# A change to a kernel

A Trainium2 kernel in Tile for eight cores. Each change is traced through the code before it is run; then its result is given, and at the end why.

## The inputs

From the reference program:

~~~python
D_MODEL = 1024
BATCH = 1
SEQ = 1024
DEPTH = 1
N_Q_HEADS = 8
N_KV_HEADS = 2
HEAD_DIM = 64
Q_GROUP = N_Q_HEADS // N_KV_HEADS
ATTN_WIDTH = N_Q_HEADS * HEAD_DIM
KV_WIDTH = N_KV_HEADS * HEAD_DIM
WINDOW = 128
BLOCK = 128
N_BUCKETS = 32
MAX_DISTANCE = 128
NEG_INF = -1e30
SSM_WIDTH = D_MODEL // 2
SSM_GROUP = 16
SSM_GROUPS = SSM_WIDTH // SSM_GROUP
SSM_STATE = 64
DT_MIN = 1e-3
DT_MAX = 1e-1
N_BRANCHES = 2
D_FF = 4 * D_MODEL
IN_WIDTH = ATTN_WIDTH + 2 * KV_WIDTH + SSM_WIDTH + N_BRANCHES * D_MODEL
SPLITS = (ATTN_WIDTH, ATTN_WIDTH + KV_WIDTH, ATTN_WIDTH + 2 * KV_WIDTH,
          ATTN_WIDTH + 2 * KV_WIDTH + SSM_WIDTH, ATTN_WIDTH + 2 * KV_WIDTH + SSM_WIDTH + D_MODEL)
RMS_EPS = 1e-6
kernel_name = "hybrid_swa_sink_s5_gated_block"
_drawn_inputs = setup_float32
def setup_float32(seed: int = 0) -> dict:
    key = jax.random.key(0)
    ks = jax.random.split(key, 24)
    f32 = jnp.float32
    nrm = lambda k, shape, scale: jax.random.normal(k, shape, f32) * scale
    n_idx = jnp.arange(SSM_STATE, dtype=f32)
    return {
        "x": jax.random.normal(ks[0], (BATCH, SEQ, D_MODEL), f32),
        "norm_mix_pre": 1.0 + nrm(ks[1], (DEPTH, D_MODEL), 0.05),
        "norm_mix_post": 1.0 + nrm(ks[2], (DEPTH, D_MODEL), 0.05),
        "norm_mlp_pre": 1.0 + nrm(ks[3], (DEPTH, D_MODEL), 0.05),
        "norm_mlp_post": 1.0 + nrm(ks[4], (DEPTH, D_MODEL), 0.05),
        "w_in": nrm(ks[5], (DEPTH, D_MODEL, IN_WIDTH), D_MODEL ** -0.5),
        "rel_bias": nrm(ks[6], (N_BUCKETS, N_Q_HEADS), 0.5),
        "sinks": nrm(ks[7], (DEPTH, N_Q_HEADS), 0.5),
        "lam_re": -0.5 + nrm(ks[8], (DEPTH, SSM_GROUPS, SSM_STATE), 0.02),
        "lam_im": math.pi * n_idx + nrm(ks[9], (DEPTH, SSM_GROUPS, SSM_STATE), 0.02),
        "log_dt": jax.random.uniform(ks[10], (DEPTH, SSM_GROUPS), f32,
                                     math.log(DT_MIN), math.log(DT_MAX)),
        "b_re": nrm(ks[11], (DEPTH, SSM_GROUPS, SSM_STATE, SSM_GROUP), SSM_GROUP ** -0.5),
        "b_im": nrm(ks[12], (DEPTH, SSM_GROUPS, SSM_STATE, SSM_GROUP), SSM_GROUP ** -0.5),
        "c_re": nrm(ks[13], (DEPTH, SSM_GROUPS, SSM_GROUP, SSM_STATE), SSM_STATE ** -0.5),
        "c_im": nrm(ks[14], (DEPTH, SSM_GROUPS, SSM_GROUP, SSM_STATE), SSM_STATE ** -0.5),
        "d_skip": nrm(ks[15], (DEPTH, SSM_WIDTH), 1.0),
        "w_glu": nrm(ks[16], (DEPTH, SSM_WIDTH, SSM_WIDTH), SSM_WIDTH ** -0.5),
        "w_attn_branch": nrm(ks[17], (DEPTH, ATTN_WIDTH, D_MODEL), ATTN_WIDTH ** -0.5),
        "w_ssm_branch": nrm(ks[18], (DEPTH, SSM_WIDTH, D_MODEL), SSM_WIDTH ** -0.5),
        "w_out": nrm(ks[19], (DEPTH, D_MODEL, D_MODEL), D_MODEL ** -0.5),
        "w_ff_in": nrm(ks[20], (DEPTH, D_MODEL, D_FF), D_MODEL ** -0.5),
        "w_ff_out": nrm(ks[21], (DEPTH, D_FF, D_MODEL), D_FF ** -0.5),
    }
def setup_float32(seed=0):
    import zlib
    import numpy as np
    out = dict(_drawn_inputs(seed))
    spreads = {}
    factors = {'sinks': 23.348, 'lam_re': 64.0, 'b_re': 2.729, 'b_im': 2.8, 'c_re': 2.741, 'c_im': 2.772}
    for name, (base, spread) in spreads.items():
        noise = np.random.default_rng([zlib.crc32(name.encode()), seed]).standard_normal(out[name].shape)
        drawn = base * np.exp(spread * noise) if base else spread * noise
        out[name] = __import__('jax').numpy.asarray(drawn.astype(out[name].dtype))
    for name, factor in factors.items():
        out[name] = (out[name] * factor).astype(out[name].dtype)
    return out
def setup_inputs():
    return {k: jnp.asarray(v).astype(jnp.bfloat16) for k, v in setup_float32(0).items()}
~~~

## The kernel

This version passes the check below. Parts that the changes do not touch are left out, as marked.

~~~python
import math
import numpy as np
import concourse.bass as bass
from concourse import mybir
from concourse.kernels.custom_comms import mesh
from concourse import libnrt
F32 = mybir.dt.float32
BF = mybir.dt.bfloat16
ACT = mybir.ActivationFunctionType
ALU = mybir.AluOpType
AX = mybir.AxisListType
GROUPS = [list(range(8))]
ALL = ("core_a", "core_b", "hbm")
EPS = 1e-6
NA = 34
NJ = NA + 2
NK = NJ + 128
MAGIC = 12582912.0
TAGS = {
    "oall0": "wu", "oall1": "wq", "fb": "wg0",
    "wo0": "cw1_w0", "wo1": "cw1_w1", "wo2": "cv1_w0", "wo3": "cv1_w1",
    "cv2_w0": "cv1_w0", "cv2_w1": "cv1_w1", "cw2_w0": "cw1_w0", "cw2_w1": "cw1_w1",
    "ang": "wf1", "rnd": "wf2", "o2": "bias", "trig": "wf1b",
    "x1b": "wb", "h2": "gs", "ob": "wa", "tg2": "x_halo", "zT": "x_halo", "gw": "pr",
    "h2a0": "wu", "h2a1": "wq", "fa0": "ma", "fa1": "x_halo",
}
H2A, FT, FR = ("wu", "wq"), ("wu", "wq"), ("wab", "wsb")
def input_shard_spec():
    return {
        "x": (None, ALL, None), "w_ff_in": (None, None, ALL), "w_ff_out": (None, ALL, None),
        "lam_re": (None, ALL, None), "lam_im": (None, ALL, None), "log_dt": (None, ALL), "d_skip": (None, ALL),
        "b_re": (None, ALL, None, None), "b_im": (None, ALL, None, None),
        "c_re": (None, ALL, None, None), "c_im": (None, ALL, None, None),
    }
def _bf16(a):
    import ml_dtypes
    return np.asarray(a, np.float32).astype(ml_dtypes.bfloat16)
def _consts():
    ident = np.eye(128, dtype=np.float32)
# ... lines 40 to 69 left out
def kernel(tc, ins, outs):
# ... lines 71 to 78 left out
    x1_d = nc.dram_tensor("x1_rows", [128, 1024], BF)
    vec_d = nc.dram_tensor("bias_vec", [8, 384], BF)
    NODE = libnrt.TRN2_NUM_CORES_PER_NODE
    place = {a.logical: a.pa for a in (libnrt.ArmIdentity(k, n=NODE) for k in range(NODE))}
    def engines(src, dst):
        return libnrt.get_dma_mask_from_physical(src.phys, dst.phys)
    SYNC = mybir.DependencyInfo(mybir.DependencyClass.Sync, mybir.DependencyReason.DATA)
    import contextlib
    with contextlib.ExitStack() as st:
        cp = st.enter_context(tc.sbuf_pool(name="cp", bufs=1))
        early = contextlib.ExitStack()
        ps_m = early.enter_context(tc.psum_pool(name="ps_m", bufs=8))
        def bank(name, dt=F32, pool=None):
            return (pool or ps_m).tile([128, 512 if dt == F32 else 1024], dt, name=name, tag="ps")
        def T(shape, dt, name):
            return cp.tile(shape, dt, name=name, tag=TAGS.get(name, name))
        def half(tags, name):
            r = []
            for i, tg in enumerate(tags):
                t = cp.tile([128, 2, 2, 8, 128], BF, name=f"{name}{i}", tag=TAGS.get(tg, tg))
                r += [t[:, 0], t[:, 1]]
            return r
        V, G, S, P = nc.vector, nc.gpsimd, nc.scalar, nc.tensor
        ET = mybir.EngineType
        st.enter_context(tc.manual_schedule(engines={ET.PE, ET.DVE, ET.Activation, ET.SP, ET.Pool}))
        x_own = T([128, 1024], BF, "x_own")
        ident = T([128, 128], BF, "ident")
# ... lines 106 to 109 left out
        ldt = T([128, 4], BF, "ldt")
# ... lines 111 to 126 left out
        pid = nc.scalar.partition_id()
        halo = T([128, 1], BF, "halo")
        nc.scalar.dma_start(out=halo[:], in_=halo_d[bass.ds(pid, 1)].squeeze(0))
        S.preload_act_table_set("natural_log_exp_and_others")
        wu = T([128, 8, 512], BF, "wu")
        wkv = T([128, 8, 256], BF, "wkv")
        wq = T([128, 8, 512], BF, "wq")
        wg = [T([128, 8, 512], BF, f"wg{i}") for i in range(2)]
# ... lines 135 to 138 left out
        wsb = T([128, 4, 1024], BF, "wsb")
        win = ins["w_in"][0]
        chain = []
        def wload(out, in_):
            i = nc.sync.dma_start(out=out, in_=in_)
            if len(chain) >= 4:
                tc.add_manual_dep(i.ins, chain[-4].name, SYNC, reason="order of loads")
            chain.append(i.ins)
        def wcols(out, src, c0, n, parts):
            for a in range(parts):
                k = 8 // parts
                wload(out[:, a * k:(a + 1) * k, :],
                      src[a * k * 128:(a + 1) * k * 128, c0:c0 + n].rearrange("(k p) c -> p k c", p=128))
# ... lines 152 to 154 left out
        def wcol(out, src, c0, n, a, parts):
            k = 8 // parts
            wload(out[:, a * k:(a + 1) * k, :],
                  src[a * k * 128:(a + 1) * k * 128, c0:c0 + n].rearrange("(k p) c -> p k c", p=128))
        def load_b(t, n, h):
            nc.sync.dma_start(out=t[64 * h:64 * h + 64], in_=ins[n][0].rearrange("g p c -> p g c"))
# ... lines 161 to 175 left out
        wcol(wq, win, 0, 512, 2, 4)
        def tt(eng, out, a, b, op):
            return eng.tensor_tensor(out, a, b, op)
        fl = lambda a: a.rearrange("p g k -> p (g k)")
        epst = T([128, 1], F32, "epst")
        lnhalf = T([128, 1], F32, "lnhalf")
        ones = T([128, 128], F32, "ones")
        wz = T([128, 512], BF, "wz")
        V.memset(wz[:], 0.0)
        def warm(n):
            wmp = bank("wmp")
            for _ in range(n):
                P.matmul(wmp[:], wz[:, 0:128], wz[:], start=True, stop=True)
# ... lines 189 to 196 left out
        G.tensor_copy(zt[:, :, 48:64], ident[:].rearrange("p (t c) -> p t c", t=8))
        V.memset(epst[:], EPS)
        V.memset(ones[:], 1.0)
        V.memset(lnhalf[:], math.log(0.5))
        V.memset(relb[32:33, :], 1.0)
        kv = [T([128, 256], BF, f"kv{i}") for i in range(2)]
        V.memset(kv[0][:], 0.0)
        Bpad = T([128, 4, 15, 16], BF, "Bpad")
        Epad = T([128, 4, 16, 16], BF, "Epad")
        Rt = T([128, 4, 128], F32, "Rt")
        gc = T([128, 4, 128], BF, "gc")
        gg = T([128, 4, 128], BF, "gg")
        for ap in (Bpad[:], Epad[:, :, 0:7, :], Rt[:, :, 0:1], gc[:, :, 0:1], gg[:, :, 0:1]):
            V.memset(ap, 0.0)
        junk = T([128, 1024], BF, "junk")
        dt = T([128, 4], F32, "dt")
        ss = T([128, 1], F32, "rs_ss")
        rs = T([128, 1], F32, "rs")
        S.activation(dt[:], ldt[:], ACT.Exp)
        S.activation(junk[:], x_own[:], ACT.Square, accum_out=ss[:])
        ptp = bank("ptp")
        P.matmul(ptp[:, 0:8], p_in[:], ident[0:8, 0:8], start=True, stop=True)
        gtp = bank("gtp")
        P.matmul(gtp[:, 0:8], g_in[:], ident[0:8, 0:8], start=True, stop=True)
        pt = T([128, 8], F32, "pt")
        gpre = T([128, 8], F32, "gpre")
        glate = T([128, 20], F32, "glate")
        gmix, gmlp, gpost, dcol = gpre[:], glate[:, 0:8], glate[:, 8:16], glate[:, 16:20]
        li, lr = pt[:, 0:4], pt[:, 4:8]
        lrdt = T([128, 4], F32, "lrdt")
        phi = T([128, 4], F32, "phi")
        tw = T([128, 4], F32, "tw")
        marg = T([128, 4, NA], F32, "marg")
        mag = T([128, 4, NA], F32, "mag")
        V.tensor_copy(pt[:], ptp[:, 0:8])
        tt(V, phi[:], li, dt[:], ALU.mult)
        tt(V, lrdt[:], lr, dt[:], ALU.mult)
        V.tensor_scalar(phi[:], phi[:], 1.0 / (2 * math.pi), None, ALU.mult)
        V.tensor_copy(gpre[:], gtp[:, 0:8])
        V.tensor_scalar(tw[:], phi[:], MAGIC, MAGIC, ALU.add, ALU.subtract)
        tt(V, marg[:], mo[:, 0, 0:NA].unsqueeze(1).to_broadcast([128, 4, NA]),
           lrdt[:].unsqueeze(2).to_broadcast([128, 4, NA]), ALU.mult)
        tt(V, phi[:], phi[:], tw[:], ALU.subtract)
        hT = T([128, 8, 128], BF, "hT")
        tp = bank("hT_tp", BF)
        for k in range(8):
            P.transpose(tp[:, 128 * k:128 * k + 128], x_own[:, 128 * k:128 * k + 128], ident[:])
        warm(2)
        for q in range(2):
            tt(V, hT[:, 4 * q:4 * q + 4, :], tp[:, 512 * q:512 * q + 512].rearrange("p (k t) -> p k t", k=4),
               gmix[:, 4 * q:4 * q + 4].unsqueeze(2).to_broadcast([128, 4, 128]), ALU.mult)
        S.activation(rs[:], ss[:], ACT.Ln, bias=epst[:], scale=1.0 / 1024)
        S.activation(rs[:], rs[:], ACT.Exp, scale=-0.5)
        S.activation(mag[:], marg[:], ACT.Exp)
        S.preload_act_table(ACT.Sin)
        drs = T([128, 128], F32, "drs")
        V.tensor_scalar(drs[:], ident[:], rs[:], None, ALU.mult)
        rsb = T([128, 128], F32, "rsb")
        trig = T([128, 4, NJ], F32, "trig")
        CS = T([128, 2, 4, 128], F32, "CS")
        ang = T([128, 4, NK], F32, "ang")
        rnd = T([128, 4, NK], F32, "rnd")
        Ct, St = CS[:, 0], CS[:, 1]
        TWO_PI = 2 * math.pi * (1 - 1e-6)
# ... lines 261 to 263 left out
        tt(V, ang[:, :, 0:NJ], ang[:, :, 0:NJ], rnd[:, :, 0:NJ], ALU.subtract)
        S.activation(trig[:], ang[:, :, 0:NJ], ACT.Sin, scale=TWO_PI)
        xT = T([128, 8, 128], BF, "xT")
        S.copy(xT[:].rearrange("p k t -> p (k t)"), tp[:])
        rbp = bank("rbp")
        up = [bank(f"up{g}") for g in range(4)]
        for k in range(8):
            for g in range(4):
                P.matmul(up[g][:, 0:128], wu[:, k].rearrange("p (c m) -> p m c", m=4)[:, g], hT[:, k, :], start=(k == 0), stop=(k == 7))
            if k == 5:
                P.matmul(rbp[:, 0:128], ones[:], drs[:], start=True, stop=True)
# ... lines 275 to 280 left out
        V.tensor_copy(rsb[:], rbp[:, 0:128])
        a8, r8 = ang[:, :, NJ:NK], rnd[:, :, NJ:NK]
        for g in range(4):
            G.tensor_scalar(a8[:, g], mo[:, 0, NJ:NK], phi[:, g:g + 1], None, ALU.mult)
        G.tensor_scalar(r8[:, 0:2], a8[:, 0:2], MAGIC, MAGIC, ALU.add, ALU.subtract)
        u_own = T([128, 4, 8, 16], BF, "u_own")
        for g in range(4):
            tt(V, u_own[:, g], up[g][:, 0:128].rearrange("p (k s) -> p s k", s=8),
               rsb[:].rearrange("p (k s) -> p s k", s=8), ALU.mult)
        uT = T([64, 8, 128], BF, "uT")
        xch = contextlib.ExitStack()
        cu = xch.enter_context(tc.collective(replica_groups=GROUPS, shared_outs=[uT[:], kv[0][:]], sems=2))
        inc = cu.remote_dma_broadcast_einops(uT[:], u_own[:].rearrange("p g s k -> p g (s k)"), remote_sem=cu.sems[0],
                                             rearrange="R (S c) g t -> S (g c) R t", sizes=dict(c=16))
        cu.wait_inc(cu.sems[0], inc, acquire=[uT[:]])
        G.tensor_scalar(r8[:, 2:4], a8[:, 2:4], MAGIC, MAGIC, ALU.add, ALU.subtract)
        tt(G, a8, a8, r8, ALU.subtract)
# ... lines 298 to 302 left out
        cT = T([128, 2, 4, 16], F32, "cT")
        S.copy(cT[:].rearrange("p a g c -> p (a g c)"), ctp[:, 0:128])
        S.activation(Ct, a8, ACT.Sin, scale=TWO_PI / 2)
        S.activation(Ct, Ct, ACT.Square)
        S.activation(St, a8, ACT.Sin, scale=TWO_PI)
        pw = T([128, 4, NA], F32, "pw")
        tt(V, pw[:], trig[:, :, 0:NA], mag[:], ALU.mult)
        glp_ = bank("glate")
        P.matmul(glp_[:, 0:16], gl_in[:], ident[0:16, 0:16], start=True, stop=True)
        P.matmul(glp_[:, 16:20], d_in[:], ident[0:4, 0:4], start=True, stop=True)
        kp1 = bank("kp1")
        for k in range(8):
            P.matmul(kp1[:, 0:256], hT[:, k, :], wkv[:, k, :], start=(k == 0), stop=(k == 7))
        vp_ = bank("biasvec")
        P.matmul(vp_[0:8, 0:384], relb[:], oh[:], start=True, stop=True)
        bvec = T([8, 384], BF, "bvec")
        bias = T([128, 8, 256], BF, "bias")
# ... lines 320 to 331 left out
        A1, A2, Q1, Q2 = pw[:, :, 0:8], pw[:, :, 8:16], pw[:, :, 16:25], pw[:, :, 25:34]
        F1 = T([128, 4, 8], F32, "F1")
        F2 = T([128, 4, 8], F32, "F2")
# ... lines 335 to 342 left out
        def cmul(eng, out, X1, Y1, X2, Y2, op, n, name):
            bx = lambda a: a.unsqueeze(3).to_broadcast([128, 4, n, 16])
            by = lambda a: a.unsqueeze(2).to_broadcast([128, 4, n, 16])
            w0 = T([128, 4, n, 16], F32, name + "_w0")
            w1 = T([128, 4, n, 16], F32, name + "_w1")
            tt(eng, w0[:], bx(X1), by(Y1), ALU.mult)
            tt(eng, w1[:], bx(X2), by(Y2), ALU.mult)
            tt(eng, out, w0[:], w1[:], op)
        BR, BI = bt[0][:], bt[1][:]
        V1 = T([128, 4, 8, 16], BF, "V1")
        V2 = T([128, 4, 8, 16], BF, "V2")
        W2 = T([128, 4, 8, 16], BF, "W2")
        cmul(G, Epad[:, :, 7:16, :], Q1, cT[:, 0], Q2, cT[:, 1], ALU.add, 9, "cw1")
        G.tensor_copy(Rt[:, :, 1:128], mag[:, :, 24:25].to_broadcast([128, 4, 127]))
        cmul(G, W2[:], Q2[:, :, 1:9], cT[:, 0], Q1[:, :, 1:9], cT[:, 1], ALU.subtract, 8, "cw2")
        V.tensor_copy(glate[:], glp_[:, 0:20])
        cmul(V, V1[:], F1[:], BR, F2[:], BI, ALU.add, 8, "cv1")
        V.tensor_copy(Bpad[:, :, 7, :], V1[:, :, 7, :])
        wgr = T([128, 4, 512], BF, "wgr")
        own_rows = lambda n, g: ins[n][0].rearrange("(r g c) o -> g r c o", g=4, c=16)[g]
# ... lines 363 to 367 left out
        for a in range(2):
            wload(wab[64 * a:64 * a + 64], ins["w_attn_branch"][0][256 * a:256 * a + 256].rearrange("(j d) c -> d j c", d=64))
        rs8 = T([128, 1], F32, "rs8")
        V.tensor_scalar(rs8[:], rs[:], 0.125, None, ALU.mult)
        dg = T([128, 4, 128], BF, "dg")
        U = T([128, 4, 128], BF, "U")
        for gh in range(2):
# ... lines 375 to 381 left out
            S.copy(U[:, 2 * gh:2 * gh + 2, :].rearrange("p g k -> p (g k)"), Up[:, 0:256])
        qp = bank("qp")
        def query(ks):
            for k in ks:
                P.matmul(qp[:], hT[:, k, :], wq[:, k, :], start=(k == 0), stop=(k == 7))
        vp = bank("vp", BF)
        Vt = []
        def vtrans(i, v):
            for g in range(4):
                P.transpose(vp[:, 512 * i + 128 * g:512 * i + 128 * g + 128], v[:, g].rearrange("p s c -> p (s c)"), ident[:])
            vt = T([128, 4, 128], BF, f"Vt{i}")
            S.copy(fl(vt[:]), vp[:, 512 * i:512 * i + 512])
            Vt.append(vt)
        def vmul(i):
            vv = bank(f"v{i}p")
            for g in range(4):
                P.matmul(vv[:, 128 * g:128 * g + 128], Vt[i][:, g, :], U[:, g, :], start=True, stop=True)
            return vv
        query(range(3))
        vtrans(0, V1)
        S.activation(kv[1][:], kp1[:, 0:256], ACT.Copy, scale=rs[:])
        S.copy(bvec[:], vp_[0:8, 0:384])
        nc.scalar.dma_start(out=vec_d[:, :], in_=bvec[:])
        for arm in tc.SwitchCoreId([ET.Pool], n=NODE):
            rank = arm.logical % 8
            if rank < 7:
                nxt = place[arm.logical + 1]
                cu.remote_dma(kv[0][:], kv[1][:], remote_sem=cu.sems[1], pid=nxt.pnc, routing_id=nxt.rid,
                              dma_engine_mask=engines(arm.pa, nxt))
            if rank > 0:
                cu.wait_inc(cu.sems[1], bin(engines(place[arm.logical - 1], arm.pa)).count("1"), acquire=[kv[0][:]])
        xch.close()
        cmul(V, V2[:], F1[:], BI, F2[:], BR, ALU.subtract, 8, "cv2")
        V.tensor_scalar(Ct, Ct, -2.0, 1.0, ALU.mult, ALU.add)
        query(range(3, 4))
        v1p = vmul(0)
        query(range(4, 6))
        vtrans(1, V2)
        for g in range(4):
            S.activation(dg[:, g, :], ident[:], ACT.Copy, scale=dcol[:, g:g + 1])
        S.preload_act_table(ACT.Gelu_apprx_tanh)
        query(range(6, 8))
        v2p = vmul(1)
        nc.sync.dma_start(out=bias[:], in_=bass.AP(vec_d, 0, [[1, 128], [384, 8], [1, 256]]))
        for g in range(4):
            wload(wgr[:, g], own_rows("w_glu", g))
        wcols(wg[1], win, 1280 + 512, 512, 4)
        for a in range(4):
            wload(wsb[:, a, :], own_rows("w_ssm_branch", a))
        wcols(wg[2], win, 1280 + 1024, 512, 4)
        wcols(wg[3], win, 1280 + 1536, 512, 4)
# ... lines 433 to 452 left out
        hTs = T([128, 8, 128], BF, "hTs")
        for h in range(2):
            c = slice(64 * h, 64 * h + 64)
            V.scalar_tensor_tensor(hTs[:, :, c], hT[:, :, c], 0.5, rsb[:, c].unsqueeze(1).to_broadcast([128, 8, 64]), ALU.mult, ALU.mult)
        V.tensor_scalar(bias[:, :, 0:128], bias[:, :, 0:128], halo[:], None, ALU.add)
        q_sb = T([128, 4, 2, 64], BF, "q_sb")
        S.activation(q_sb[:], qp[:].rearrange("p (a j d) -> p j a d", a=2, j=4), ACT.Copy, scale=rs8[:])
        warm(1)
        yp = bank("yp")
        z = T([128, 4, 128], BF, "z")
        for g in range(4):
# ... lines 464 to 466 left out
            P.matmul(o, W2[:, g].rearrange("p s c -> p (s c)"), gg[:, g, :], start=False, stop=True)
        S.activation(fl(z[:]), yp[:], ACT.Gelu_apprx_tanh)
        hs = lambda h: slice(64 * h, 64 * h + 64)
        gt = T([128, 2, 2, 512], BF, "gt")
        def gate(gp, i, h):
            for m in range(4):
                ch = 4 * (i % 2) + m
                for k in range(8):
                    P.matmul(gp[:, 64 * ch:64 * ch + 64], wg[i][:, k, 128 * m:128 * m + 128], hTs[:, k, hs(h)], start=(k == 0), stop=(k == 7))
        def gate_t(i, h, gp):
            S.activation(gt[:, i, h, :], gp[:], ACT.Tanh)
        zp = [bank("zp0"), bank("zp1")]
        qkp = bank("qkp", BF)
        gaA = bank("gaA")
        gaB = bank("gaB")
        gate(gaA, 0, 0)
# ... lines 483 to 510 left out
        gate(gaB, 0, 1)
# ... lines 512 to 527 left out
        def exps(n):
            for h in (2 * n, 2 * n + 1):
                S.activation(pr[:, h % 4, h // 4, :], sp[n][:, 256 * (h % 2):256 * (h % 2) + 256], ACT.Exp, bias=nm[:, h:h + 1], accum_out=sums[:, h:h + 1])
        def normalise(a):
            c = slice(4 * a, 4 * a + 4)
            tt(V, es[:, c], sinks[:, c], nm[:, c], ALU.add)
            S.activation(es[:, c], es[:, c], ACT.Exp)
            tt(V, sums[:, c], sums[:, c], es[:, c], ALU.add)
            V.reciprocal(sums[:, c], sums[:, c])
            for j in range(4):
                h = j + 4 * a
                V.tensor_scalar(pr[:, j, a, :], pr[:, j, a, :], sums[:, h:h + 1], None, ALU.mult)
# ... lines 540 to 558 left out
        def ssm_branch(h):
            yb = bank(f"ys{h}")
            for ch in range(8):
                for g in range(4):
                    P.matmul(yb[:, 64 * ch:64 * ch + 64], wsb[:, g, 128 * ch:128 * ch + 128], z2[:, g, hs(h)], start=(g == 0), stop=(g == 3))
            return yb
        def ssm_gate(h, yb):
            V.scalar_tensor_tensor(mg[:, h, :], gt[:, 1, h, :], 1.0, yb[:], ALU.add, ALU.mult)
        ysA = ssm_branch(0)
        gsA = bank("gsA")
# ... lines 569 to 581 left out
        def attn_branch(h):
            yb = bank(f"ya{h}")
            for ch in range(8):
                for j in range(4):
                    P.matmul(yb[:, 64 * ch:64 * ch + 64], wab[:, j, 128 * ch:128 * ch + 128], aT[:, h, j, :], start=(j == 0), stop=(j == 3))
            return yb
        def merge(h, yb):
            for q in range(2):
                c = slice(256 * q, 256 * q + 256)
                V.scalar_tensor_tensor(ma[:, h, c], gt[:, 0, h, c], 1.0, yb[:, c], ALU.add, ALU.mult)
                tt(V, mg[:, h, c], mg[:, h, c], ma[:, h, c], ALU.add)
        gsB = bank("gsB")
# ... lines 594 to 614 left out
        wf2 = T([128, 4, 1024], BF, "wf2")
# ... lines 616 to 629 left out
        def w_out(h, kh):
            if kh == 0:
                wop[h] = bank(f"wop{h}")
            for ch in range(8):
                for k in range(4 * kh, 4 * kh + 4):
                    P.matmul(wop[h][:, 64 * ch:64 * ch + 64], wo[k // 2][:, k % 2, 128 * ch:128 * ch + 128], mg[:, h, 64 * k:64 * k + 64],
                             start=(k == 0 and ch == 0), stop=(k == 7 and ch == 7))
            if kh == 1:
                for q in range(2):
                    S.activation(sqv[:, h, 4 * q:4 * q + 4, :].rearrange("p k t -> p (k t)"), wop[h][:, 256 * q:256 * q + 256], ACT.Square)
        def post_weight(h):
            for q in range(2):
                tt(V, gw[:, h, 4 * q:4 * q + 4, :], wop[h][:, 256 * q:256 * q + 256].rearrange("p (k t) -> p k t", k=4),
                   gpost[:, 4 * q:4 * q + 4].unsqueeze(2).to_broadcast([128, 4, 64]), ALU.mult)
        def token_scale(h):
            ssb = bank(f"ssb{h}")
            for k in range(8):
                P.matmul(ssb[:, 0:64], onesb[:], sqv[:, h, k, :], start=(k == 0), stop=(k == 7))
            S.activation(roh[:, h], ssb[:, 0:64], ACT.Ln, bias=epst[:], scale=0.25 / 1024)
            S.activation(roh[:, h], roh[:, h], ACT.Exp, bias=lnhalf[:], scale=-0.5)
        def residual(h, i, eng):
            c = slice(2 * i, 2 * i + 2)
            tt(eng, gw[:, h, c, :], gw[:, h, c, :], roh[:, h].unsqueeze(1).to_broadcast([128, 2, 64]), ALU.mult)
            tt(eng, h2[:, h, c, :], gw[:, h, c, :], xT[:, c, hs(h)], ALU.add)
        def wf1_weight(k):
            if k < 6:
                V.tensor_scalar(wf1[:, k, :], wf1[:, k, :], gmlp[:, k:k + 1], None, ALU.mult)
            else:
                S.activation(wf1[:, k, :], wf1[:, k, :], ACT.Copy, scale=gmlp[:, k:k + 1])
# ... lines 659 to 692 left out
        def ff1(h, k, m):
            if k == 0:
                fps[m] = bank(f"f{h}{m}")
            P.matmul(fps[m][:], wf1[:, k, 128 * m:128 * m + 128], h2a[h][:, k // 2, :, 64 * (k % 2):64 * (k % 2) + 64],
                     start=(k == 0), stop=(k == 7))
        def exchange(h):
            for i in range(4):
                sem, o = cc.sems[4 * h + i], h2a[h][:, i]
                inc = cc.remote_dma_broadcast_einops(o, h2[:, h, 2 * i:2 * i + 2, :].rearrange("p a t -> p (a t)"), remote_sem=sem,
                                                     repeat="R p f -> S p R f")
                cc.wait_inc(sem, inc, acquire=[o])
        exchange(0)
        for h in range(2):
            for k in range(6):
# ... lines 707 to 715 left out
                if (h, k) == (1, 0):
                    x1p = bank("x1p", BF)
# ... lines 718 to 720 left out
                    ss3 = bank("ss3")
# ... lines 722 to 735 left out
                if (h, k) == (1, 4):
                    vlp = bank("vlp")
# ... lines 738 to 747 left out
        early.close()
        ps_o = st.enter_context(tc.psum_pool(name="ps_o", bufs=4, reuse_waits="tile"))
        ps_e = st.enter_context(tc.psum_pool(name="ps_e", bufs=4, reuse_waits="tile"))
        fT = half(FT, "fT")
        fr_ = half(FR, "fr")
# ... lines 753 to 756 left out
        outp = cp.tile([128, 8, 1024], BF, name="outp", tag="wgB")
# ... lines 758 to 761 left out
        def exchange_f(b, c):
            inc = cc.remote_dma_broadcast_einops(fr_[b][:, c], fT[b][:, c], remote_sem=cc.sems[b], rearrange="R (S p) f -> S (R p) f",
                                                 sizes=dict(p=16), local_sem=cc.sems[16])
            sends.append(G.remote_dma_broadcast_local_sem_inc)
            return inc
        sends = []
        def ffn2(b):
            inc = 0
            for n in range(2):
# ... lines 771 to 782 left out
                else:
                    S.copy(fT[b][:, c], o[:])
                    inc += exchange_f(b, c if b == 7 else slice(0, 1024))
            cc.wait_inc(cc.sems[b], inc, acquire=[fr_[b]])
            if b >= 2:
                total(b - 2)
        def fold(b):
            f = bank(f"fin{b}", F32, ps_e)
            for i in range(2):
                for q in range(4):
                    e = 2 * q + i
                    P.matmul(f[32 * q:32 * q + 32, 0:128], zsel[:, 112 - 16 * i:144 - 16 * i], fr_[b][:, 128 * e:128 * e + 128],
                             start=(i == 0), stop=(i == 1))
            S.activation(junk[:, 0:128], f[:, 0:128], ACT.Square, accum_out=s4[:, b:b + 1])
            tt(V, o2[:, b, :], f[:, 0:128], gq[:], ALU.mult)
        def total(b):
            t = bank(f"tot{b}", F32, ps_e)
            P.matmul(t[:, 0:1], gsum[:], s4[:, b:b + 1], start=True, stop=True)
            c = r4[:, b:b + 1]
            S.activation(c, t[:, 0:1], ACT.Ln, bias=vq[:, b:b + 1], scale=1.0 / 1024)
            S.activation(c, c, ACT.Exp, scale=-0.5)
            V.scalar_tensor_tensor(ob[:, b, :], o2[:, b, :], c, x1q[:, b, :], ALU.mult, ALU.add)
        def gather(b):
            sem, done = cc.sems[8 + b], cc.sems[16]
            for arm in tc.SwitchCoreId([ET.Pool, ET.SP], n=NODE):
# ... lines 808 to 816 left out
                if b == 7:
                    cc.wait_inc(done, 8 * bin(mask).count("1") + sum(sends), acquire_for_writing=[ob[:], *fT], block_collective=True)
                if rank == 0:
                    cc.wait_inc(sem, sum(bin(engines(place[first + r], home)).count("1") for r in range(8)), acquire=[outp[:, b]])
                    nc.sync.dma_start(out=ov[b], in_=outp[:, b, :])
        with tc.collective(replica_groups=GROUPS, shared_outs=[*fr_, outp[:]], sems=17) as cc:
# ... lines 823 to 830 left out
~~~

## The check

Each version is built for the chip and then run in the instruction-level simulator with its race detector on. The run must end, and the outputs must be finite and agree with the reference within bounds. A version can fail by a data race, a semaphore race, a deadlock, NaN or inf, wrong values, a read of memory that it has not written, or a refusal by the build. The simulator fills memory that was never written with NaN and refuses most reads of bytes that still belong to an earlier tile. Tile gives a tile its slot at its first write; tiles of one tag take their slots in the order in which the code first writes them, while other ready work may be reordered; a deadlock over slots is found when the kernel is built. The race detector takes semaphore waits and drains, with what follows from them, as order. Queue order serves between TensorE's matmuls and transposes, except in the row-tile case below; on another engine it does not order a compute instruction's write after an earlier compute instruction's read, whatever the distance. It also counts as data races, when nothing orders them, two engines on one PSUM bank and 32-partition quadrant, reads included; two matmuls from different row tiles of one tiling mode into one bank and quadrant; and two Pool instructions in which different Q7 cores both read or both write the same 16 partitions, the cores being counted from each operand's start partition. A wait on an engine's compute instruction covers its earlier compute instructions. Most reads of SBUF or PSUM bytes last written under another tensor's name are refused, padding included.

## Change 1, to the kernel above

~~~diff
--- before.py
+++ after.py
@@ -18,8 +18,7 @@
 MAGIC = 12582912.0
 TAGS = {
     "oall0": "wu", "oall1": "wq", "fb": "wg0",
-    "wo0": "cw1_w0", "wo1": "cw1_w1", "wo2": "cv1_w0", "wo3": "cv1_w1",
-    "cv2_w0": "cv1_w0", "cv2_w1": "cv1_w1", "cw2_w0": "cw1_w0", "cw2_w1": "cw1_w1",
+    "wo0": "cw_w0", "wo1": "cw_w1", "xs": "wf2",
     "ang": "wf1", "rnd": "wf2", "o2": "bias", "trig": "wf1b",
     "x1b": "wb", "h2": "gs", "ob": "wa", "tg2": "x_halo", "zT": "x_halo", "gw": "pr",
     "h2a0": "wu", "h2a1": "wq", "fa0": "ma", "fa1": "x_halo",
@@ -87,9 +86,11 @@
     with contextlib.ExitStack() as st:
         cp = st.enter_context(tc.sbuf_pool(name="cp", bufs=1))
         early = contextlib.ExitStack()
-        ps_m = early.enter_context(tc.psum_pool(name="ps_m", bufs=8))
-        def bank(name, dt=F32, pool=None):
-            return (pool or ps_m).tile([128, 512 if dt == F32 else 1024], dt, name=name, tag="ps")
+        ps_m = early.enter_context(tc.psum_pool(name="ps_m", bufs=6))
+        def bank(name, dt=F32, pool=None, tag="ps", bufs=None):
+            return (pool or ps_m).tile([128, 512 if dt == F32 else 1024], dt, name=name, tag=tag, bufs=bufs)
+        def small(name, dt=F32):
+            return bank(name, dt, tag="pg", bufs=2)
         def T(shape, dt, name):
             return cp.tile(shape, dt, name=name, tag=TAGS.get(name, name))
         def half(tags, name):
@@ -124,10 +125,10 @@
             nc.gpsimd.dma_start(out=call[:, i], in_=ins[n][0].rearrange("g c p -> (g c) p"))
         for i, n in enumerate(("norm_mlp_pre", "norm_mix_post")):
             nc.gpsimd.dma_start(out=gl_in[8 * i:8 * i + 8, :], in_=ins[n][0].rearrange("(k p) -> k p", p=128))
+        S.preload_act_table_set("natural_log_exp_and_others")
         pid = nc.scalar.partition_id()
         halo = T([128, 1], BF, "halo")
         nc.scalar.dma_start(out=halo[:], in_=halo_d[bass.ds(pid, 1)].squeeze(0))
-        S.preload_act_table_set("natural_log_exp_and_others")
         wu = T([128, 8, 512], BF, "wu")
         wkv = T([128, 8, 256], BF, "wkv")
         wq = T([128, 8, 512], BF, "wq")
@@ -179,11 +180,10 @@
         fl = lambda a: a.rearrange("p g k -> p (g k)")
         epst = T([128, 1], F32, "epst")
         lnhalf = T([128, 1], F32, "lnhalf")
-        ones = T([128, 128], F32, "ones")
         wz = T([128, 512], BF, "wz")
         V.memset(wz[:], 0.0)
         def warm(n):
-            wmp = bank("wmp")
+            wmp = small("wmp")
             for _ in range(n):
                 P.matmul(wmp[:], wz[:, 0:128], wz[:], start=True, stop=True)
         warm(8)
@@ -196,7 +196,6 @@
                           ident[0:64, 16 * m:16 * m + 16].rearrange("p (g c) -> p g c", g=4))
         G.tensor_copy(zt[:, :, 48:64], ident[:].rearrange("p (t c) -> p t c", t=8))
         V.memset(epst[:], EPS)
-        V.memset(ones[:], 1.0)
         V.memset(lnhalf[:], math.log(0.5))
         V.memset(relb[32:33, :], 1.0)
         kv = [T([128, 256], BF, f"kv{i}") for i in range(2)]
@@ -210,14 +209,16 @@
             V.memset(ap, 0.0)
         junk = T([128, 1024], BF, "junk")
         dt = T([128, 4], F32, "dt")
-        ss = T([128, 1], F32, "rs_ss")
+        ss = T([128, 2], F32, "rs_ss")
         rs = T([128, 1], F32, "rs")
-        S.activation(dt[:], ldt[:], ACT.Exp)
-        S.activation(junk[:], x_own[:], ACT.Square, accum_out=ss[:])
+        sv = T([128, 1], F32, "rs_v")
         ptp = bank("ptp")
         P.matmul(ptp[:, 0:8], p_in[:], ident[0:8, 0:8], start=True, stop=True)
         gtp = bank("gtp")
         P.matmul(gtp[:, 0:8], g_in[:], ident[0:8, 0:8], start=True, stop=True)
+        tp = bank("xT_tp", BF)
+        for k in range(8):
+            P.transpose(tp[:, 128 * k:128 * k + 128], x_own[:, 128 * k:128 * k + 128], ident[:])
         pt = T([128, 8], F32, "pt")
         gpre = T([128, 8], F32, "gpre")
         glate = T([128, 20], F32, "glate")
@@ -228,30 +229,38 @@
         tw = T([128, 4], F32, "tw")
         marg = T([128, 4, NA], F32, "marg")
         mag = T([128, 4, NA], F32, "mag")
+        V.scalar_tensor_tensor(junk[:, 512:1024], x_own[:, 512:1024], 1.0, x_own[:, 512:1024], ALU.mult, ALU.mult, accum_out=ss[:, 1:2])
+        V.tensor_scalar(sv[:], ss[:, 1:2], 1.0 / 1024, EPS, ALU.mult, ALU.add)
+        S.activation(junk[:, 0:512], x_own[:, 0:512], ACT.Square, accum_out=ss[:, 0:1])
+        S.activation(dt[:], ldt[:], ACT.Exp)
+        S.activation(rs[:], ss[:, 0:1], ACT.Ln, bias=sv[:], scale=1.0 / 1024)
+        S.activation(rs[:], rs[:], ACT.Exp, scale=-0.5)
         V.tensor_copy(pt[:], ptp[:, 0:8])
         tt(V, phi[:], li, dt[:], ALU.mult)
         tt(V, lrdt[:], lr, dt[:], ALU.mult)
         V.tensor_scalar(phi[:], phi[:], 1.0 / (2 * math.pi), None, ALU.mult)
-        V.tensor_copy(gpre[:], gtp[:, 0:8])
-        V.tensor_scalar(tw[:], phi[:], MAGIC, MAGIC, ALU.add, ALU.subtract)
         tt(V, marg[:], mo[:, 0, 0:NA].unsqueeze(1).to_broadcast([128, 4, NA]),
            lrdt[:].unsqueeze(2).to_broadcast([128, 4, NA]), ALU.mult)
+        S.activation(mag[:], marg[:], ACT.Exp)
+        S.preload_act_table(ACT.Sin)
+        xs = T([128, 1024], BF, "xs")
+        for q in range(2):
+            c = slice(512 * q, 512 * q + 512)
+            V.tensor_scalar(xs[:, c], x_own[:, c], rs[:], None, ALU.mult)
+        V.tensor_scalar(tw[:], phi[:], MAGIC, MAGIC, ALU.add, ALU.subtract)
+        V.tensor_copy(gpre[:], gtp[:, 0:8])
         tt(V, phi[:], phi[:], tw[:], ALU.subtract)
         hT = T([128, 8, 128], BF, "hT")
-        tp = bank("hT_tp", BF)
+        warm(1)
+        tps = bank("hT_tp", BF)
         for k in range(8):
-            P.transpose(tp[:, 128 * k:128 * k + 128], x_own[:, 128 * k:128 * k + 128], ident[:])
+            P.transpose(tps[:, 128 * k:128 * k + 128], xs[:, 128 * k:128 * k + 128], ident[:])
         warm(2)
         for q in range(2):
-            tt(V, hT[:, 4 * q:4 * q + 4, :], tp[:, 512 * q:512 * q + 512].rearrange("p (k t) -> p k t", k=4),
+            tt(V, hT[:, 4 * q:4 * q + 4, :], tps[:, 512 * q:512 * q + 512].rearrange("p (k t) -> p k t", k=4),
                gmix[:, 4 * q:4 * q + 4].unsqueeze(2).to_broadcast([128, 4, 128]), ALU.mult)
-        S.activation(rs[:], ss[:], ACT.Ln, bias=epst[:], scale=1.0 / 1024)
-        S.activation(rs[:], rs[:], ACT.Exp, scale=-0.5)
-        S.activation(mag[:], marg[:], ACT.Exp)
-        S.preload_act_table(ACT.Sin)
-        drs = T([128, 128], F32, "drs")
-        V.tensor_scalar(drs[:], ident[:], rs[:], None, ALU.mult)
-        rsb = T([128, 128], F32, "rsb")
+        xT = T([128, 8, 128], BF, "xT")
+        S.copy(xT[:].rearrange("p k t -> p (k t)"), tp[:])
         trig = T([128, 4, NJ], F32, "trig")
         CS = T([128, 2, 4, 128], F32, "CS")
         ang = T([128, 4, NK], F32, "ang")
@@ -263,30 +272,23 @@
         V.tensor_scalar(rnd[:, :, 0:NJ], ang[:, :, 0:NJ], MAGIC, MAGIC, ALU.add, ALU.subtract)
         tt(V, ang[:, :, 0:NJ], ang[:, :, 0:NJ], rnd[:, :, 0:NJ], ALU.subtract)
         S.activation(trig[:], ang[:, :, 0:NJ], ACT.Sin, scale=TWO_PI)
-        xT = T([128, 8, 128], BF, "xT")
-        S.copy(xT[:].rearrange("p k t -> p (k t)"), tp[:])
-        rbp = bank("rbp")
         up = [bank(f"up{g}") for g in range(4)]
         for k in range(8):
             for g in range(4):
                 P.matmul(up[g][:, 0:128], wu[:, k].rearrange("p (c m) -> p m c", m=4)[:, g], hT[:, k, :], start=(k == 0), stop=(k == 7))
-            if k == 5:
-                P.matmul(rbp[:, 0:128], ones[:], drs[:], start=True, stop=True)
         sm = T([128, 12, 4], F32, "sm")
         ar, ai, den, t0, t1, fr, fi, nr = [sm[:, i, :] for i in range(8)]
         tt(V, t0, lr, lr, ALU.mult)
         tt(V, t1, li, li, ALU.mult)
         tt(V, den, t0, t1, ALU.add)
         V.reciprocal(den, den)
-        V.tensor_copy(rsb[:], rbp[:, 0:128])
         a8, r8 = ang[:, :, NJ:NK], rnd[:, :, NJ:NK]
         for g in range(4):
             G.tensor_scalar(a8[:, g], mo[:, 0, NJ:NK], phi[:, g:g + 1], None, ALU.mult)
         G.tensor_scalar(r8[:, 0:2], a8[:, 0:2], MAGIC, MAGIC, ALU.add, ALU.subtract)
         u_own = T([128, 4, 8, 16], BF, "u_own")
         for g in range(4):
-            tt(V, u_own[:, g], up[g][:, 0:128].rearrange("p (k s) -> p s k", s=8),
-               rsb[:].rearrange("p (k s) -> p s k", s=8), ALU.mult)
+            (V.tensor_copy if g < 2 else S.copy)(u_own[:, g], up[g][:, 0:128].rearrange("p (k s) -> p s k", s=8))
         uT = T([64, 8, 128], BF, "uT")
         xch = contextlib.ExitStack()
         cu = xch.enter_context(tc.collective(replica_groups=GROUPS, shared_outs=[uT[:], kv[0][:]], sems=2))
@@ -302,9 +304,6 @@
                 P.matmul(ctp[64 * h:64 * h + 64, 64 * i:64 * i + 64], call[:, i, :], ident[0:64, 0:64], start=True, stop=True)
         cT = T([128, 2, 4, 16], F32, "cT")
         S.copy(cT[:].rearrange("p a g c -> p (a g c)"), ctp[:, 0:128])
-        S.activation(Ct, a8, ACT.Sin, scale=TWO_PI / 2)
-        S.activation(Ct, Ct, ACT.Square)
-        S.activation(St, a8, ACT.Sin, scale=TWO_PI)
         pw = T([128, 4, NA], F32, "pw")
         tt(V, pw[:], trig[:, :, 0:NA], mag[:], ALU.mult)
         glp_ = bank("glate")
@@ -315,7 +314,20 @@
             P.matmul(kp1[:, 0:256], hT[:, k, :], wkv[:, k, :], start=(k == 0), stop=(k == 7))
         vp_ = bank("biasvec")
         P.matmul(vp_[0:8, 0:384], relb[:], oh[:], start=True, stop=True)
+        S.copy(glate[:], glp_[:, 0:20])
+        S.copy(kv[1][:], kp1[:, 0:256])
         bvec = T([8, 384], BF, "bvec")
+        S.copy(bvec[:], vp_[0:8, 0:384])
+        nc.scalar.dma_start(out=vec_d[:, :], in_=bvec[:])
+        dg = T([128, 4, 128], BF, "dg")
+        for g in range(4):
+            S.activation(dg[:, g, :], ident[:], ACT.Copy, scale=dcol[:, g:g + 1])
+        qp = bank("qp")
+        def query(ks):
+            for k in ks:
+                P.matmul(qp[:], hT[:, k, :], wq[:, k, :], start=(k == 0), stop=(k == 7))
+        warm(3)
+        query(range(2))
         bias = T([128, 8, 256], BF, "bias")
         m1 = mag[:, :, 6]
         tt(V, ar, m1, trig[:, :, NA], ALU.mult)
@@ -340,24 +352,26 @@
         tt(V, ft[:, 1], A1, b8(fi), ALU.mult)
         tt(V, F1[:], F1[:], ft[:, 0], ALU.add)
         tt(V, F2[:], F2[:], ft[:, 1], ALU.subtract)
-        def cmul(eng, out, X1, Y1, X2, Y2, op, n, name):
-            bx = lambda a: a.unsqueeze(3).to_broadcast([128, 4, n, 16])
-            by = lambda a: a.unsqueeze(2).to_broadcast([128, 4, n, 16])
-            w0 = T([128, 4, n, 16], F32, name + "_w0")
-            w1 = T([128, 4, n, 16], F32, name + "_w1")
-            tt(eng, w0[:], bx(X1), by(Y1), ALU.mult)
-            tt(eng, w1[:], bx(X2), by(Y2), ALU.mult)
-            tt(eng, out, w0[:], w1[:], op)
+        bx = lambda a, n: a.unsqueeze(3).to_broadcast([128, 4, n, 16])
+        by = lambda a, n: a.unsqueeze(2).to_broadcast([128, 4, n, 16])
         BR, BI = bt[0][:], bt[1][:]
-        V1 = T([128, 4, 8, 16], BF, "V1")
-        V2 = T([128, 4, 8, 16], BF, "V2")
-        W2 = T([128, 4, 8, 16], BF, "W2")
-        cmul(G, Epad[:, :, 7:16, :], Q1, cT[:, 0], Q2, cT[:, 1], ALU.add, 9, "cw1")
+        w0 = T([128, 4, 9, 16], F32, "cw_w0")
+        w1 = T([128, 4, 9, 16], F32, "cw_w1")
+        tt(G, w0[:], bx(Q1, 9), by(cT[:, 0], 9), ALU.mult)
+        tt(G, w1[:], bx(Q2, 9), by(cT[:, 1], 9), ALU.mult)
+        tt(G, Epad[:, :, 7:16, :], w0[:], w1[:], ALU.add)
         G.tensor_copy(Rt[:, :, 1:128], mag[:, :, 24:25].to_broadcast([128, 4, 127]))
-        cmul(G, W2[:], Q2[:, :, 1:9], cT[:, 0], Q1[:, :, 1:9], cT[:, 1], ALU.subtract, 8, "cw2")
-        V.tensor_copy(glate[:], glp_[:, 0:20])
-        cmul(V, V1[:], F1[:], BR, F2[:], BI, ALU.add, 8, "cv1")
-        V.tensor_copy(Bpad[:, :, 7, :], V1[:, :, 7, :])
+        W2, V1, V2 = [[T([128, 4, 8, 16], BF, f"{n}{i}") for i in range(2)] for n in ("W2", "V1", "V2")]
+        Q1s = T([128, 4, 8], F32, "Q1s")
+        G.tensor_scalar(Q1s[:], Q1[:, :, 1:9], -1.0, None, ALU.mult)
+        tt(G, W2[0][:], bx(Q2[:, :, 1:9], 8), by(cT[:, 0], 8), ALU.mult)
+        tt(G, W2[1][:], bx(Q1s[:], 8), by(cT[:, 1], 8), ALU.mult)
+        tt(V, V1[0][:], bx(F1[:], 8), by(BR, 8), ALU.mult)
+        tt(V, V1[1][:], bx(F2[:], 8), by(BI, 8), ALU.mult)
+        tt(V, Bpad[:, :, 7, :], V1[0][:, :, 7, :], V1[1][:, :, 7, :], ALU.add)
+        V.tensor_scalar(F2[:], F2[:], -1.0, None, ALU.mult)
+        tt(V, V2[0][:], bx(F1[:], 8), by(BI, 8), ALU.mult)
+        tt(V, V2[1][:], bx(F2[:], 8), by(BR, 8), ALU.mult)
         wgr = T([128, 4, 512], BF, "wgr")
         own_rows = lambda n, g: ins[n][0].rearrange("(r g c) o -> g r c o", g=4, c=16)[g]
         wcol(wq, win, 0, 512, 3, 4)
@@ -365,11 +379,42 @@
         wcol(wg[0], win, 1280, 512, 1, 4)
         wcol(wg[0], win, 1280, 512, 2, 4)
         wcol(wg[0], win, 1280, 512, 3, 4)
+        wcols(wg[1], win, 1280 + 512, 512, 4)
+        nc.sync.dma_start(out=bias[:], in_=bass.AP(vec_d, 0, [[1, 128], [384, 8], [1, 256]]))
+        for g in range(4):
+            wload(wgr[:, g], own_rows("w_glu", g))
+        for a in range(4):
+            wload(wsb[:, a, :], own_rows("w_ssm_branch", a))
+        wcols(wg[2], win, 1280 + 1024, 512, 4)
+        wcols(wg[3], win, 1280 + 1536, 512, 4)
         for a in range(2):
             wload(wab[64 * a:64 * a + 64], ins["w_attn_branch"][0][256 * a:256 * a + 256].rearrange("(j d) c -> d j c", d=64))
-        rs8 = T([128, 1], F32, "rs8")
-        V.tensor_scalar(rs8[:], rs[:], 0.125, None, ALU.mult)
-        dg = T([128, 4, 128], BF, "dg")
+        for arm in tc.SwitchCoreId([ET.Pool], n=NODE):
+            rank = arm.logical % 8
+            if rank < 7:
+                nxt = place[arm.logical + 1]
+                cu.remote_dma(kv[0][:], kv[1][:], remote_sem=cu.sems[1], pid=nxt.pnc, routing_id=nxt.rid,
+                              dma_engine_mask=engines(arm.pa, nxt))
+            if rank > 0:
+                cu.wait_inc(cu.sems[1], bin(engines(place[arm.logical - 1], arm.pa)).count("1"), acquire=[kv[0][:]])
+        xch.close()
+        def vtrans(i, v):
+            vp = bank(f"vp{i}")
+            for g in range(4):
+                for w in range(2):
+                    P.matmul(vp[:, 128 * g:128 * g + 128], v[w][:, g].rearrange("p s c -> p (s c)"), ident[:], start=(w == 0), stop=(w == 1))
+            vt = T([128, 4, 128], BF, f"Vt{i}")
+            S.copy(fl(vt[:]), vp[:])
+            return vt
+        def vmul(i):
+            vv = bank(f"v{i}p")
+            for g in range(4):
+                P.matmul(vv[:, 128 * g:128 * g + 128], Vt[i][:, g, :], U[:, g, :], start=True, stop=True)
+            return vv
+        Vt = [vtrans(0, V1)]
+        S.activation(Ct, a8, ACT.Sin, scale=TWO_PI / 2)
+        S.activation(Ct, Ct, ACT.Square)
+        S.activation(St, a8, ACT.Sin, scale=TWO_PI)
         U = T([128, 4, 128], BF, "U")
         for gh in range(2):
             Up = bank(f"Up{gh}")
@@ -379,57 +424,15 @@
                         s = 2 * q + i
                         P.matmul(Up[32 * q:32 * q + 32, 128 * (g % 2):128 * (g % 2) + 128], zg[0:64, g, 112 - 16 * i:144 - 16 * i],
                                  uT[:, :, 16 * s:16 * s + 16], start=(i == 0), stop=(i == 1))
-            S.copy(U[:, 2 * gh:2 * gh + 2, :].rearrange("p g k -> p (g k)"), Up[:, 0:256])
-        qp = bank("qp")
-        def query(ks):
-            for k in ks:
-                P.matmul(qp[:], hT[:, k, :], wq[:, k, :], start=(k == 0), stop=(k == 7))
-        vp = bank("vp", BF)
-        Vt = []
-        def vtrans(i, v):
-            for g in range(4):
-                P.transpose(vp[:, 512 * i + 128 * g:512 * i + 128 * g + 128], v[:, g].rearrange("p s c -> p (s c)"), ident[:])
-            vt = T([128, 4, 128], BF, f"Vt{i}")
-            S.copy(fl(vt[:]), vp[:, 512 * i:512 * i + 512])
-            Vt.append(vt)
-        def vmul(i):
-            vv = bank(f"v{i}p")
-            for g in range(4):
-                P.matmul(vv[:, 128 * g:128 * g + 128], Vt[i][:, g, :], U[:, g, :], start=True, stop=True)
-            return vv
-        query(range(3))
-        vtrans(0, V1)
-        S.activation(kv[1][:], kp1[:, 0:256], ACT.Copy, scale=rs[:])
-        S.copy(bvec[:], vp_[0:8, 0:384])
-        nc.scalar.dma_start(out=vec_d[:, :], in_=bvec[:])
-        for arm in tc.SwitchCoreId([ET.Pool], n=NODE):
-            rank = arm.logical % 8
-            if rank < 7:
-                nxt = place[arm.logical + 1]
-                cu.remote_dma(kv[0][:], kv[1][:], remote_sem=cu.sems[1], pid=nxt.pnc, routing_id=nxt.rid,
-                              dma_engine_mask=engines(arm.pa, nxt))
-            if rank > 0:
-                cu.wait_inc(cu.sems[1], bin(engines(place[arm.logical - 1], arm.pa)).count("1"), acquire=[kv[0][:]])
-        xch.close()
-        cmul(V, V2[:], F1[:], BI, F2[:], BR, ALU.subtract, 8, "cv2")
+            (S.copy if gh else V.tensor_copy)(U[:, 2 * gh:2 * gh + 2, :].rearrange("p g k -> p (g k)"), Up[:, 0:256])
         V.tensor_scalar(Ct, Ct, -2.0, 1.0, ALU.mult, ALU.add)
-        query(range(3, 4))
+        Vt.append(vtrans(1, V2))
+        query(range(2, 4))
         v1p = vmul(0)
         query(range(4, 6))
-        vtrans(1, V2)
-        for g in range(4):
-            S.activation(dg[:, g, :], ident[:], ACT.Copy, scale=dcol[:, g:g + 1])
+        v2p = vmul(1)
+        query(range(6, 8))
         S.preload_act_table(ACT.Gelu_apprx_tanh)
-        query(range(6, 8))
-        v2p = vmul(1)
-        nc.sync.dma_start(out=bias[:], in_=bass.AP(vec_d, 0, [[1, 128], [384, 8], [1, 256]]))
-        for g in range(4):
-            wload(wgr[:, g], own_rows("w_glu", g))
-        wcols(wg[1], win, 1280 + 512, 512, 4)
-        for a in range(4):
-            wload(wsb[:, a, :], own_rows("w_ssm_branch", a))
-        wcols(wg[2], win, 1280 + 1024, 512, 4)
-        wcols(wg[3], win, 1280 + 1536, 512, 4)
         tz = bank("tz")
         Mt = T([128, 4, 128], BF, "Mt")
         for g in range(4):
@@ -450,36 +453,33 @@
         V.tensor_tensor_scan(fl(gs[:]), fl(Rt[:]), fl(wa[:]), 0.0, ALU.mult, ALU.add)
         tt(V, gc[:, :, 1:128], gs[:, :, 0:127], Ct[:, :, 0:127], ALU.mult)
         tt(V, gg[:, :, 1:128], gs[:, :, 0:127], St[:, :, 0:127], ALU.mult)
-        hTs = T([128, 8, 128], BF, "hTs")
-        for h in range(2):
-            c = slice(64 * h, 64 * h + 64)
-            V.scalar_tensor_tensor(hTs[:, :, c], hT[:, :, c], 0.5, rsb[:, c].unsqueeze(1).to_broadcast([128, 8, 64]), ALU.mult, ALU.mult)
         V.tensor_scalar(bias[:, :, 0:128], bias[:, :, 0:128], halo[:], None, ALU.add)
         q_sb = T([128, 4, 2, 64], BF, "q_sb")
-        S.activation(q_sb[:], qp[:].rearrange("p (a j d) -> p j a d", a=2, j=4), ACT.Copy, scale=rs8[:])
-        warm(1)
+        S.activation(q_sb[:], qp[:].rearrange("p (a j d) -> p j a d", a=2, j=4), ACT.Copy, scale=0.125)
+        hs = lambda h: slice(64 * h, 64 * h + 64)
+        gt = T([128, 2, 2, 512], BF, "gt")
+        def gate(gp, i, h):
+            for m in range(4):
+                ch = 4 * (i % 2) + m
+                for k in range(8):
+                    P.matmul(gp[:, 64 * ch:64 * ch + 64], wg[i][:, k, 128 * m:128 * m + 128], hT[:, k, hs(h)], start=(k == 0), stop=(k == 7))
+        def gate_t(i, h, gp):
+            S.activation(gt[:, i, h, :], gp[:], ACT.Tanh, scale=0.5)
+        gaA = small("gaA")
+        gaB = small("gaB")
+        gate(gaA, 0, 0)
+        gate(gaB, 0, 1)
         yp = bank("yp")
         z = T([128, 4, 128], BF, "z")
         for g in range(4):
             o = yp[:, 128 * g:128 * g + 128]
             P.matmul(o, Mt[:, g, :], U[:, g, :], start=True, stop=False)
             P.matmul(o, Epad[:, g, 8:16, :].rearrange("p s c -> p (s c)"), gc[:, g, :], start=False, stop=False)
-            P.matmul(o, W2[:, g].rearrange("p s c -> p (s c)"), gg[:, g, :], start=False, stop=True)
+            for i in range(2):
+                P.matmul(o, W2[i][:, g].rearrange("p s c -> p (s c)"), gg[:, g, :], start=False, stop=(i == 1))
         S.activation(fl(z[:]), yp[:], ACT.Gelu_apprx_tanh)
-        hs = lambda h: slice(64 * h, 64 * h + 64)
-        gt = T([128, 2, 2, 512], BF, "gt")
-        def gate(gp, i, h):
-            for m in range(4):
-                ch = 4 * (i % 2) + m
-                for k in range(8):
-                    P.matmul(gp[:, 64 * ch:64 * ch + 64], wg[i][:, k, 128 * m:128 * m + 128], hTs[:, k, hs(h)], start=(k == 0), stop=(k == 7))
-        def gate_t(i, h, gp):
-            S.activation(gt[:, i, h, :], gp[:], ACT.Tanh)
         zp = [bank("zp0"), bank("zp1")]
         qkp = bank("qkp", BF)
-        gaA = bank("gaA")
-        gaB = bank("gaB")
-        gate(gaA, 0, 0)
         zT = T([64, 1024], BF, "zT")
         zTv = zT[:].rearrange("p (k t) -> p t k", t=8)
         for q in range(2):
@@ -508,7 +508,6 @@
         nm = T([128, 8], F32, "nm")
         sums = T([128, 8], F32, "sums")
         es = T([128, 8], F32, "es")
-        gate(gaB, 0, 1)
         pr = T([128, 4, 2, 256], BF, "pr")
         sp = []
         for n in range(4):
@@ -565,7 +564,7 @@
         def ssm_gate(h, yb):
             V.scalar_tensor_tensor(mg[:, h, :], gt[:, 1, h, :], 1.0, yb[:], ALU.add, ALU.mult)
         ysA = ssm_branch(0)
-        gsA = bank("gsA")
+        gsA = small("gsA")
         gate(gsA, 2, 0)
         ysB = ssm_branch(1)
         prT = T([128, 2, 2, 4, 128], BF, "prT")
@@ -590,7 +589,7 @@
                 c = slice(256 * q, 256 * q + 256)
                 V.scalar_tensor_tensor(ma[:, h, c], gt[:, 0, h, c], 1.0, yb[:, c], ALU.add, ALU.mult)
                 tt(V, mg[:, h, c], mg[:, h, c], ma[:, h, c], ALU.add)
-        gsB = bank("gsB")
+        gsB = small("gsB")
         gate(gsB, 2, 1)
         op = bank("op")
         for h in range(2):
@@ -642,7 +641,7 @@
                 tt(V, gw[:, h, 4 * q:4 * q + 4, :], wop[h][:, 256 * q:256 * q + 256].rearrange("p (k t) -> p k t", k=4),
                    gpost[:, 4 * q:4 * q + 4].unsqueeze(2).to_broadcast([128, 4, 64]), ALU.mult)
         def token_scale(h):
-            ssb = bank(f"ssb{h}")
+            ssb = small(f"ssb{h}")
             for k in range(8):
                 P.matmul(ssb[:, 0:64], onesb[:], sqv[:, h, k, :], start=(k == 0), stop=(k == 7))
             S.activation(roh[:, h], ssb[:, 0:64], ACT.Ln, bias=epst[:], scale=0.25 / 1024)
@@ -714,11 +713,11 @@
                     coll.close()
                     S.activation(junk[:], h2[:].rearrange("p h k t -> p (h k t)"), ACT.Square)
                 if (h, k) == (1, 0):
-                    x1p = bank("x1p", BF)
+                    x1p = small("x1p", BF)
                     for k in range(8):
                         for h in range(2):
                             P.transpose(x1p[64 * h:64 * h + 64, 128 * k:128 * k + 128], h2[:, h, k, :], ident[:])
-                    ss3 = bank("ss3")
+                    ss3 = small("ss3")
                     for k in range(8):
                         for h in range(2):
                             P.matmul(ss3[64 * h:64 * h + 64, 0:1], sqv[:, h, k, :], onesb[:, 0:1], start=(k == 0), stop=(k == 7))
@@ -734,7 +733,7 @@
                     V.tensor_scalar(e2[:], me[:], me[:], EPS, ALU.mult, ALU.mult)
                     V.tensor_scalar(vals[:], blk[:], e2[:], None, ALU.mult)
                 if (h, k) == (1, 4):
-                    vlp = bank("vlp")
+                    vlp = small("vlp")
                     P.matmul(vlp[:, 0:8], gsum[:], vals[:], start=True, stop=True)
                     vq = T([128, 8], F32, "vq")
                     V.tensor_copy(vq[:], vlp[:, 0:8])
~~~

### Trace

1. Hunks in order.
 - TAGS: the four `cw1_*`/`cv1_*` slots become `cw_w0`/`cw_w1` for `wo0`/`wo1`, `wo2`/`wo3` get own tags, and `xs` shares `wf2` with `rnd`.
 - PSUM: `ps` drops from 8 to 6 slots; a new tag `pg` has 2, used by `wmp`, `gaA/B`, `gsA/B`, `ssb`, `x1p`, `ss3`, `vlp`.
 - The table-set preload moves up; `ones`, `drs`, `rsb`, `rs8`, `hTs` go.
 - The sum of squares is split between V and S (`ss` [128,2], `sv`); raw `x_own` and scaled `xs` are transposed into separate banks.
 - `u_own` becomes plain copies; the Sin calls on `a8` move later; `glate`, `kv[1]`, `bvec`, `dg` move earlier.
 - `cmul` becomes pairs `W2[0/1]`, `V1[0/1]`, `V2[0/1]`, summed on PE.
 - Loads are reordered; the halo send precedes `Up`; gates move before `yp`, with `scale=0.5` in the tanh.

2. SBUF space. Removed per partition: `ones` 512, `drs` 512, `rsb` 512, `hTs` 2048, `rs8` 4: 3588 bytes. Added: three more [4,8,16] BF tiles, 3072, plus `Q1s` 128, `sv` 4 and 4 in `ss`: 3208 before padding. The `wo[k // 2][:, k % 2, ...]` tiles have 2×1024 BF = 4096 bytes, so four slots of 4096 stand before and after; `w0` at 4·9·16·4 = 2304 fits. Padding of the three small tiles cannot turn this into a meaningful growth.

3. Does `xs` on the slot of `rnd` close a cycle? `xs` is 2048 bytes; `rnd` is 4·164·4 = 2624; `wf2` 8192. `xs` is written on V, read by eight transposes into `tps`, and only later does V write `rnd`. The transposes need `xs`, `ident` and a bank, none of which needs `rnd`. The first write of `rnd` waits for PE and proceeds.

4. Do the norm values agree? `sv = ss1/1024 + EPS`, then `Ln(ss0/1024 + sv)` and `Exp(-0.5 ·)` give the same rsqrt over 1024 columns. The columns 0:512 (S) and 512:1024 (V) of `junk` and of `x_own` are disjoint, and `ss` and `sv` are F32, so the accumulation is not low precision. `sv` is a [128,1] bias written before S reads it; Tile supplies the wait. The square, exp, ln and `mag` calls all precede the Sin preload.

5. Who applies `rs` now? `hT` is `xs` transposed times `gmix`, so u, k, v and q are already scaled. `u_own` drops `rsb`, `kv[1]` drops `scale=rs`, and `q_sb` keeps 0.125. The gate formerly used 0.5·rsb·hT with Tanh; it now uses `hT` and `ACT.Tanh, scale=0.5`, which agrees. `xT` must remain unscaled for `residual`; it is copied from `tp`, which holds `x_own`.

6. Early PSUM slots. The `ps` first writes are ptp, gtp, xT_tp, hT_tp, up0, up1 in six slots. up2 and up3 reuse those of ptp and gtp, whose readers `V.tensor_copy(pt...)` and `V.tensor_copy(gpre...)` stand earlier. ctp, glate, kp1 and biasvec follow `S.copy(xT...)`, the `hT` multiplies and `u_own`, all earlier. Their own readers come before `qp`, or just after their writes. No reader needs a later PE write.

7. Middle slots. `qp` stays open across vp0, Up0, Up1, vp1, v1p, v2p and tz. vp0 is copied to `Vt[0]`, each Up to `U`, and vp1 to `Vt[1]` as it is made. At tz the open ones are qp, v1p, v2p and tz: four of six. yp comes after the read of qp by `q_sb`.

8. Late slots. wop0 and wop1 plus f00..f03 are six even if both wop are unread. f10..f13 need f0 banks free; the lines finishing h = 0 are left out, though `for h in range(2)` puts that half before the next.

9. Tag `pg`. `warm` tiles have no reader and release after their matmuls. gaA and gaB then fill both slots until a `gate_t` reads them, so gsA's gate on PE waits for that. Could the tanh of gaA sit after gsA's gate? Its call and the second half of each gate are in left-out lines, as are any further warm calls there. The printed `warm(1)` before yp, which would stand near these gates, is removed. ssb0/ssb1, x1p/ss3, then vlp come in pairs with readers between; the readers of x1p and ss3 are partly left out. Nothing printed shows a cycle.

10. Split products. V1 = F1·BR + F2·BI: two BF halves, and `vtrans` sums both through `ident` with `start=(w == 0)` in an F32 bank. The next g's `start` clears the bank's bits, as the Trainium skill's PSUM page states, but the earlier group is complete by then and its data stays. `F2` is negated after `V1[1]` reads it, so V2 = F1·BI − F2·BR holds. The in-place negation after reads on V is ordered by Tile's waits.
`Q1s` = −Q1 gives W2 = Q2·c0 − Q1·c1; yp adds both halves with `stop=(i == 1)`. `Bpad` row 7 sums the two halves on V. Rounding halves to BF adds error of BF size only.

11. Engine legality. The PSUM reads of `u_own`, `U`, `glate` and `kv[1]` are by V or S; G touches SBUF only (`Q1s`, `w0`, `w1`, `W2`). The transposes write BF banks, while `vtrans` uses matmuls into an F32 bank. `u_own` halves come from two engines but separate up banks.

12. Halo exchange. `kv[1]` is written on S before the Pool arm that sends it. The u wait stands earlier on Pool, so the order of sends is the same on every core. `Up` now reads `uT` after `xch.close()`; `uT` was acquired by `cu.wait_inc(cu.sems[0], ...)` and nothing printed writes it again. Semaphore counts are unchanged.

13. SP queue. The `bias` DMA now precedes wgr, wsb, wg[2], wg[3] and wab, and waits for `vec_d`, written through `bvec` on the S queue. S up to there needs, among others, `relb`, `oh`, `wu` and `wkv`, all loaded earlier, and `hT`, computed from earlier loads, so SP does not block its own producer. The chain index still counts only `wload`s.

14. Moved Sin calls. `Ct` and `St` read `a8` in `ang` before the table switches to Gelu; the copies between do not switch tables. `V.tensor_scalar(Ct, ...)` follows them.

15. Weighing. No printed line leads to a fault. The riskiest new access is the gate bank in a two-slot tag; `gate_t` must read gaA before gsA's first write, and its call is unseen. Among printed risks, the reuse of `wf2` by `xs` is closed by the `tps` transposes preceding the first write of `rnd`. The forecast is a pass, with a slot deadlock as the leading alternative.

Verdict before the run: it passes the check (chance of passing: 76 in 100).

### Result

The version passed the check.

## Why change 1 passed

A near version read memory that it had not written, or went out of bounds:

~~~text
concourse.bass_interp.WorkerFailure: Worker process crashed during simulation: 1 (exit code 1), 2 (exit code 1), 3 (exit code 1), 4 (exit code 1), 5 (exit code 1), 6 (exit code 1), 7 (exit code 1), 8 (exit code 1)
Worker 1 raised RuntimeError: Attempt to read data for sbuf tensor marg_222 (id: 54) accessed memory that's uninitialized
(The other workers' errors are in this exception's `raised`, and on stderr.)
~~~

From that version to this one:

~~~diff
--- before.py
+++ after.py
@@ -236,6 +236,4 @@
         S.activation(rs[:], ss[:, 0:1], ACT.Ln, bias=sv[:], scale=1.0 / 1024)
         S.activation(rs[:], rs[:], ACT.Exp, scale=-0.5)
-        S.activation(mag[:], marg[:], ACT.Exp)
-        S.preload_act_table(ACT.Sin)
         V.tensor_copy(pt[:], ptp[:, 0:8])
         tt(V, phi[:], li, dt[:], ALU.mult)
@@ -244,4 +242,6 @@
         tt(V, marg[:], mo[:, 0, 0:NA].unsqueeze(1).to_broadcast([128, 4, NA]),
            lrdt[:].unsqueeze(2).to_broadcast([128, 4, NA]), ALU.mult)
+        S.activation(mag[:], marg[:], ACT.Exp)
+        S.preload_act_table(ACT.Sin)
         xs = T([128, 1024], BF, "xs")
         for q in range(2):
~~~

The place that could most easily have broken is the new order of ScalarE calls around `marg` and `mag`. In this version `tt(V, marg[:], ...)` is written first and `S.activation(mag[:], marg[:], ACT.Exp)` follows it, so Tile sees a read after a write and makes ScalarE wait for VectorE.

The near version had that activation straight after `S.activation(rs[:], rs[:], ACT.Exp, scale=-0.5)`, above `tt(V, phi[:], ...)`, `tt(V, lrdt[:], ...)` and the write of `marg`. Dependencies follow the order in which the code traces instructions, so no earlier write existed to wait for. The message names the tensor: `sbuf tensor marg_222` "accessed memory that's uninitialized". Only the place of two lines differs between the versions, the activation and `S.preload_act_table(ACT.Sin)`.

The deciding rule, that a read waits only for writes already traced, comes from the language's tracking of accesses; that unwritten memory is refused comes from the check and the message. The passing order also keeps the Exp of `mag` before the Sin table's preload.

The same chain holds upstream: `dt` is written by `S.activation(dt[:], ldt[:], ACT.Exp)` before `lrdt` reads it, and `pt` is copied before `lr` is read.

On a chip. No chip run of this version is shown, and a pass in the simulator leaves that open.

The trace in hindsight. Step 12 is false where it says that "the u wait stands earlier on Pool" and draws the order of sends from it. `cu.wait_inc(cu.sems[0], inc, acquire=[uT[:]])`, without `block_collective=True`, only declares a count: it executes nothing and holds no engine, and this core's later accesses of `uT`, such as the `Up` matmuls, wait for it. What is the same on every core is that the code writes the broadcast of `u_own` before the arms that send `kv[1]`. No step tested the write of `marg` against its read; step 4 came nearest, listing that "the square, exp, ln and `mag` calls all precede the Sin preload", which is true but concerns tables. Step 15 put the main risk in `gaA` and `gsA` on the two `pg` slots instead. Recounted: 512+512+512+2048+4 = 3588 bytes removed and 3·1024+128+4+4 = 3208 added; `rnd` is 4·164·4 = 2624, with NK = 164. Steps 8 and 9 rested on left-out lines, and said so; the pass settles that their slots close no cycle when built.

To carry over. When activations are moved up a queue to batch them ahead of a table switch, check that the write of each operand, here `marg`, still stands earlier in the code than its read.
